# Hybrid layer: top-k indexed attention beside a gated linear recurrence, output projection

A Trainium2 kernel in raw Bass, and a series of changes to it. Each change is traced through the code, then its result is given.

`SCHEDULE` lists the steps of the layer: norms, transposes, projections by weight group, the recurrence in `turn`, the top-k rounds, attention and the output projection. The gpsimd, scalar and vector queues handle their share of each step in that order and the sync queue loads the weight quarters in it, while the tensor queue follows `TENSOR_ORDER`, which spreads the other steps between the eight chunks of each `proj`. Weights arrive in quarters through three `w_raw` slots and are split into `w_hi` and `w_lo` in a ring of six slots. PSUM banks are handed over by `Banks`, whose full count follows all turns in order and whose free counts follow the turns of each bank. All ordering between queues is by hand-counted semaphores, with most counts taken from `Order` objects built on the same schedule.

## The inputs

The reference program's inputs, by name, type and shape:

~~~text
x: float32 [1, 512, 1024]
meta_tokens: float32 [16, 1024]
mix_norm: float32 [1, 1024]
w_in: float32 [1, 1024, 4680]
idx_k_norm_g: float32 [1, 64]
idx_k_norm_b: float32 [1, 64]
attn_out_norm: float32 [1, 512]
hgrn_lb_logits: float32 [2, 512]
hgrn_out_norm: float32 [1, 128]
w_out: float32 [1, 1024, 1024]
final_norm: float32 [1024]
~~~

## The kernel

This version passes the check below. Parts that the changes do not touch are left out, as marked.

~~~python
from contextlib import ExitStack
import numpy as np
import concourse.bass as bass
from concourse import mybir
ACT = mybir.ActivationFunctionType
ALU = mybir.AluOpType
AX = mybir.AxisListType
F32 = mybir.dt.float32
F32R = mybir.dt.float32r
U8 = mybir.dt.uint8
P = 128
SEQ, D, NMETA = 512, 1024, 16
HEADS, HD = 8, 64
AW = HEADS * HD
GH, GK = 4, 128
TILES = SEQ // P
META = TILES
KC = D // P
QUARTERS = 4
KQ = KC // QUARTERS
TOPK = min(256, SEQ // 4)
RAW, RING, PROBS = 3, 6, 4
LEVELS = 7
TOP_OPS = 9
INF_LEVEL = LEVELS
EPS = 1e-6
ATTN_SCALE = HD ** -0.5
IDX_SCALE = (8 ** -0.5) * (64 ** -0.5)
NEG = -1.0e30
TAKEN = -3.0e38
IKW = 72
GROUPS = {
    "hf": (3144, 512, [0, 1, 2, 3, META]),
# ... lines 34 to 45 left out
ORDER = list(GROUPS)
def row_chunk(g, k):
    return (k + KC // 2) % KC if g in ("o0", "o1") else k
# ... lines 49 to 67 left out
PIECES = 7
BLOCKS = [(0, 64, 64, 128), (0, 32, 32, 64), (64, 96, 96, 128)]
def rope_tables():
    half = HD // 4 // 2
    inv = np.float32(500000.0) ** (-np.arange(half, dtype=np.float32) * np.float32(2.0) / np.float32(2 * half))
    pos = np.zeros((P, TILES + 1), np.float32)
    for t in range(TILES):
        pos[:, t] = NMETA + t * P + np.arange(P)
    pos[:NMETA, META] = np.arange(NMETA)
    ang = (pos[:, :, None] * inv.astype(np.float32)).astype(np.float32)
    cos, sin = np.cos(ang.astype(np.float64)), np.sin(ang.astype(np.float64))
    return (np.concatenate([cos, cos], 2).astype(np.float32), np.concatenate([-sin, sin], 2).astype(np.float32))
def schedule():
    s = []
    def proj(g, i):
        s.append(("proj", g, GROUPS[g][2][i]))
    def weights(g, *qs):
        s.extend(("weights", g, q) for q in qs)
    def group(g, between=None):
        units = GROUPS[g][2]
        nxt = ORDER[ORDER.index(g) + 1] if g != ORDER[-1] else None
        between, last = between or {}, len(s)
        for i in range(len(units)):
            if nxt:
                weights(nxt, *[q for q in range(2) if i == max(0, min(q + 1, len(units) - 2))])
            if i == len(units) - 1 and nxt:
                n = len(s) - last
                s.insert(last + (n * 2 // 3 if i else n), ("weights", nxt, 2))
                s.append(("weights", nxt, 3))
            proj(g, i)
            last = len(s)
            s.extend(between.get(i, []))
    def gates(t, hp, levels):
        return [("gate", t, hp, l) for l in levels]
    def turn(t, hp):
        last = (t, hp) == (TILES - 1, 1)
        nt, nhp = (t, 1) if hp == 0 else (t + 1, 0)
        out = [("piece", t, hp, 0)]
        if hp == 1 and not last:
            out += [("kT", nt)]
        out += [("piece", t, hp, 1), ("piece", t, hp, 2)]
        if hp == 0 and t:
            out += [("state", t - 1)]
        out += gates(t, hp, [3, 2, 1, 0, INF_LEVEL])
        if last:
            return out + [("piece", t, hp, j) for j in range(3, PIECES)] + [("out", t), ("mixH", t)]
        if hp == 1:
            out += [("suffix", t)]
        out += [("decay", nt, nhp, 1)]
        for j in range(3, PIECES):
            out += [("piece", t, hp, j)]
            if j < PIECES - 1:
                out += gates(nt, nhp, [LEVELS + 2 - j])
        out += [("decay", nt, nhp, 0)]
        if hp == 0 and t:
            out += [("mixH", t - 1)]
        if hp == 1:
            out += [("out", t)]
        return out
    def index(b):
        return [("index", b, h) for h in range(8)]
    def attend(first, last):
        out = []
        for n in range(first, last):
            b, h = divmod(n, HEADS)
            if b < TILES:
                out.append(("probT", b, h))
# ... lines 135 to 154 left out
    rounds = [(kind, r, b) for r in range(TOPK // 8) for kind in ("find", "take") for b in range(1, TILES)]
    def top(n, steps=()):
        out, steps, n = [], list(steps), min(n, len(rounds))
        for i in range(n):
            out.append(rounds.pop(0))
            out += steps[len(steps) * i // n:len(steps) * (i + 1) // n]
        return out + (steps if n == 0 else [])
    s += [("norm", 0), ("hT", 0, 0)]
    weights("hf", 0)
    s += [("hT", 0, 1), ("norm", 1)]
    weights("hf", 1, 2)
    s += [("hT", 1, 0), ("hT", 1, 1), ("norm", 2)]
    weights("hf", 3)
    s += [("floor", 0)]
    group("hf", {0: [("hT", 2, 0), ("hT", 2, 1), ("norm", 3), ("floor", 1)],
                 1: [("hT", 3, 0), ("hT", 3, 1), ("norm", META), ("gate f", 0)],
                 2: [("gate f", 1), ("hT", META, 0), ("hT", META, 1)], 3: [("gate f", 2), ("gate f", 3)],
                 4: [("gate f", META)]})
    group("ikw", {0: [("ikT",)]})
    logs = [("log", t) for t in GROUPS["hf"][2]]
    group("iq", {0: [logs[0], ("kiT",), ("ropeT", "iq", 1)],
                 1: [logs[1], ("ropeT", "iq", 2)] + index(1),
                 2: [logs[2], ("ropeT", "iq", 3)] + index(2)[0:4]})
    T = TOP_OPS
    group("hi", {0: [logs[3]] + index(2)[4:], 1: [logs[4]] + index(3)[0:4], 2: index(3)[4:], 3: top(T), 4: top(T)})
    group("hq", {0: top(T, [("suffix", META), ("kT", 0)]), 1: top(T, [("state", META)]),
                 2: top(T, [("decay", 0, 0, 1), ("decay", 0, 0, 0)]),
                 3: top(T, gates(0, 0, [6, 5, 4]))})
    group("hg", {0: turn(0, 0), 1: turn(0, 1), 2: turn(1, 0), 3: turn(1, 1)})
    group("ag", {0: turn(2, 0), 1: turn(2, 1), 2: turn(3, 0), 3: turn(3, 1)})
    group("ak", {0: top(T) + [("ropeT", "ak", META)], 1: top(T) + [("ropeT", "ak", 0)],
                 2: top(T) + [("ropeT", "ak", 1)], 3: top(T) + [("ropeT", "ak", 2)], 4: top(96)})
    group("aq", {0: [("biases",), ("ropeT", "ak", 3)], 1: [("ropeT", "aq", 0)], 2: [("ropeT", "aq", 1)], 3: [("ropeT", "aq", 2)]})
    group("av", {0: [("ropeT", "aq", 3), ("meta", 0), ("score", 0, 0), ("score", 0, 1), ("score", 0, 2)],
                 1: attend(0, 7), 2: attend(7, 13), 3: attend(13, 18) + [("mixT", 0, 1)],
                 4: [("mixT", 1, 1)] + attend(18, 22)})
    group("o0", {0: [("mixT", 2, 1)] + attend(22, 26), 1: [("mixT", 3, 1)] + attend(26, 30),
                 2: attend(30, 33) + [("mixA", 3), ("mixT", 3, 0)]})
    group("o1", {1: [("final", 0)], 2: [("final", 1)], 3: [("final", 2), ("final", 3)]})
    return s
SCHEDULE = schedule()
def fill_before(step, part):
    return {"meta": 4, "kiT": 8, "ropeT": 2, "out": 2, "decay": 0.5, "piece": 1, "state": 1, "index": 1, "score": 1,
            "probT": 1, "pv": 1, "metaT": 1, "attn": 1, "mixT": 1, "ikT": 1}.get(step[0], 0)
def tensor_order():
    order, between = [], []
    for step in SCHEDULE:
        if step[0] == "proj":
            _, g, t = step
            needs = {}
            for i, (s, _) in enumerate(between):
                if s[0] == "hT" and (s[1] == t or g in ("hq", "ikw")) or g in ("o0", "o1") and s == ("mixT", t, 1):
                    needs[0] = i + 1
                if g in ("o0", "o1") and s == ("mixT", t, 0):
                    needs[KC // 2] = i + 1
            first = needs.get(0, 0)
            order += between[:first]
            between = between[first:]
            want = np.cumsum([fill_before(*s) for s in between])
            done = 0
            for k in range(KC):
                while k and done < needs.get(k, 0) - first:
                    order.append(between[done])
                    done += 1
                order.append((step, k))
                while done < len(between) and (k == KC - 1 or want[done] * (KC - 1) <= (k + 1) * want[-1]):
                    order.append(between[done])
                    done += 1
            between = []
        else:
            between.append((step, None))
    early = [(("proj", "o1", 0), k) for k in range(KC // 2)]
    order = [o for o in order if o not in early]
    wait = order.index((("mixT", TILES - 1, 0), None))
    return order[:wait] + early + order[wait:] + between
TENSOR_ORDER = tensor_order()
class Order:
    def __init__(self, keys):
        self.keys = list(keys)
        self.n = {k: i for i, k in enumerate(self.keys)}
        assert len(self.n) == len(self.keys), [k for k in self.keys if self.keys.count(k) > 1][:5]
    def at(self, key):
        return self.n[key] + 1
class Banks:
    def __init__(self, full, free, turns):
        self.full, self.free = full, free
        self.order = Order([k for k, _ in turns])
        self.bank = dict(turns)
        seen = {}
        self.turn = {}
        for k, b in turns:
            self.turn[k] = seen.get(b, 0)
            seen[b] = self.turn[k] + 1
    def wait_free(self, eng, key):
        if self.turn[key]:
            eng.wait_ge(self.free[self.bank[key]], self.turn[key])
    def wait_full(self, eng, key):
        eng.wait_ge(self.full, self.order.at(key))
    def wait_freed(self, eng, key):
        eng.wait_ge(self.free[self.bank[key]], self.turn[key] + 1)
    def freed(self, key):
        return self.free[self.bank[key]]
def units():
    return [s[1:] for s in SCHEDULE if s[0] == "proj"]
def hymba_layer(nc, x, meta_tokens, mix_norm, w_in, idx_g, idx_b, attn_g, lb_logits, hgrn_g, w_out,
                final_g, t_ident, t_cos, t_sin, t_sums, t_after, t_kept, t_causal, out):
    with ExitStack() as ctx:
        def sb(name, shape, dt=F32, where=ctx):
            return where.enter_context(nc.sbuf_tensor(name, shape, dt))
        def sem(name):
            return ctx.enter_context(nc.semaphore(name))
# ... lines 266 to 310 left out
        with ExitStack() as r2:
# ... lines 312 to 316 left out
            E = sb("E", [P, LEVELS + 1, 2, P], where=r2)
            q_inf = sb("q_inf", [P, GH, P], where=r2)
            A = sb("A", [P, GH, P], where=r2)
            S = sb("S", [P, GH, GK], where=r2)
            hkT = sb("hkT", [P, GH, P], where=r2)
            k_end = sb("k_end", [P, 512], where=r2)
        with ExitStack() as r2:
            kT = sb("kT", [P, 4, SEQ], where=r2)
            kmT = sb("kmT", [P, 4, 2 * NMETA], where=r2)
            V = sb("V", [P, TILES, 512], where=r2)
# ... lines 327 to 340 left out
        bank = [ctx.enter_context(nc.psum_tensor(f"bank{i}", [P, 512], F32)) for i in range(8)]
# ... lines 342 to 372 left out
        def of(*kinds):
            return [s for s in SCHEDULE if s[0] in kinds]
# ... lines 375 to 389 left out
                mi_turns.append((s, 6))
            if s[0] == "state":
                mi_turns.append((s, 6))
            if s[0] in ("out", "attn"):
                mi_turns.append((s, 7))
        mi = Banks(full["mi"], free["mi"], mi_turns)
        quarters = Order([s[1:] for s in of("weights")])
        def lo_on_pool(n):
            g, q = quarters.keys[n]
            return q == 1 if g == "hf" else q % 2 == 0 if g in ("ikw", "iq") else g not in ("o0", "o1")
        lo_pool = Order([k for i, k in enumerate(quarters.keys) if lo_on_pool(i)])
        lo_dve = Order([k for i, k in enumerate(quarters.keys) if not lo_on_pool(i)])
        used = Order([k for k in quarters.keys if k[1] != QUARTERS - 1])
        def wait_lo(eng, key):
            if key in lo_pool.n:
                eng.wait_ge(s_wlo_pool, lo_pool.at(key))
            else:
                eng.wait_ge(s_wlo_dve, lo_dve.at(key))
        def wait_slot_used(eng, n):
            if n >= RING:
                g, q = quarters.keys[n - RING]
                if q == QUARTERS - 1:
                    pj.wait_full(eng, (g, GROUPS[g][2][-1]))
                else:
                    eng.wait_ge(s_wused, used.at((g, q)))
# ... lines 415 to 436 left out
        yunits = Order([u for u in units() if u[0] in ("o0", "o1")])
        def rows_of(t):
            return NMETA if t == META else P
        def cols_of(t):
            return slice(SEQ, SEQ + NMETA) if t == META else slice(t * P, (t + 1) * P)
        def temp_of(u):
            return temp[0:(rows_of(u[1]) if u[0] == "hf" else P), temps.n[u] % 2, :]
        def f_of(t):
            if t == META:
                return k_end[0:NMETA, :]
            return E[:, :, :, :].rearrange("p l h t -> p (l h t)")[:, t * 512:(t + 1) * 512]
        def wait_temp(eng, u):
            n = temps.n[u]
            if n < 2:
                return
            old = temps.keys[n - 2]
            if old[0] == "hf":
                eng.wait_ge(s_fk, hfs.at(old[1]))
            else:
                pj.wait_freed(eng, old)
        def heads_of(ap, n=HEADS):
            return ap.rearrange("p (h d) -> p h d", h=n)
        block = ctx.enter_context(nc.Block())
        @block.sync
        def _(sp):
            def load_x(t):
                r = rows_of(t)
                n = norms.n[t]
                if n >= 3:
                    tr.wait_full(sp, ("hT", norms.keys[n - 3], 1))
                src = meta_tokens if t == META else x[0, t * P:(t + 1) * P, :]
                sp.dma_start(x_t[0:r, n % 3, :], src).then_inc(s_xin[t], 16)
            def load_w(n):
                g, q = quarters.keys[n]
                c0, width, _ = GROUPS[g]
                w = w_out[0] if g in ("o0", "o1") else w_in[0]
                k0 = row_chunk(g, q * KQ)
                src = w[k0 * P:(k0 + KQ) * P, c0:c0 + width]
                if n >= RAW:
                    wait_lo(sp, quarters.keys[n - RAW])
                sp.dma_start(w_raw[:, n % RAW, :, 0:width], src.rearrange("(k p) c -> p k c", p=P))\
                    .then_inc(s_raw[n % RAW], 16)
            def load_tables():
                sp.dma_start(staged[:, 0:1024], t_sums).then_inc(s_staged, 16)
                sp.dma_start(staged[:, 1024:1152], t_after).then_inc(s_staged, 16)
                sp.dma_start(staged[:, 1152:1152 + 6 * P], t_kept.rearrange("p j t -> p (j t)")).then_inc(s_staged, 16)
                sp.dma_start(cos[:], t_cos).then_inc(s_rot, 16)
                sp.dma_start(sin[:], t_sin).then_inc(s_rot, 16)
                sp.dma_start(bias[0][:], t_causal).then_inc(s_causal, 16)
                sp.dma_start(gcol[:, 0:4], attn_g.rearrange("o (k p) -> p (o k)", p=P),
                              allow_slow_non_contiguous=True).then_inc(s_gcol, 16)
                for k in range(4, 8):
                    sp.dma_start(gcol[:, k:k + 1], hgrn_g.rearrange("o (k p) -> p (o k)", p=P),
                                  allow_slow_non_contiguous=True).then_inc(s_gcol, 16)
            load_x(0)
            load_w(0)
            load_w(1)
            load_x(1)
            load_w(2)
            load_x(2)
            sp.dma_start(logits, lb_logits.rearrange("(o a) c -> o a c", o=1).broadcast_to([P, 2, 512]))\
                .then_inc(s_logits, 16)
            load_w(3)
            load_x(3)
            load_tables()
            load_w(4)
            load_x(META)
            for n in range(5, len(quarters.keys)):
                load_w(n)
                if quarters.keys[n] == ("o0", 0):
                    pj.wait_freed(sp, ("av", META))
                    sp.wait_ge(s_vzero, 2)
                    for h in range(HEADS):
                        sp.dma_start(V_meta[h * NMETA:(h + 1) * NMETA, h * HD:(h + 1) * HD],
                                     v_row[:, h * HD:(h + 1) * HD]).then_inc(s_vm, 16)
                    sp.dma_start(fb[:], final_g.rearrange("(o c) -> o c", o=1).broadcast_to([P, D])).then_inc(s_fb, 16)
                if quarters.keys[n] == ("ikw", 3):
                    tr.wait_full(sp, ("hT", META, 1))
                    sp.dma_start(idx_gb[:, 0, :], idx_g[0:1, :].broadcast_to([P, 64])).then_inc(s_idxg, 16)
                    sp.dma_start(idx_gb[:, 1, :], idx_b[0:1, :].broadcast_to([P, 64])).then_inc(s_idxg, 16)
                if quarters.keys[n] == ("o0", 3):
                    sp.wait_ge(s_mixH, 4)
                    for t in range(TILES):
                        sp.dma_start(y[:, t, :], x[0, t * P:(t + 1) * P, :]).then_inc(s_xres[t], 16)
            for t in range(TILES):
                sp.wait_ge(s_fin, t + 1)
                sp.dma_start(out[0, t * P:(t + 1) * P, :], y[:, t, :]).then_inc(s_out, 16)
            sp.wait_ge(s_out, 16 * TILES)
        @block.gpsimd
        def _(pool):
            steps = [0]
            def link(ins):
                steps[0] += 1
                ins.then_inc(s_p, 1)
                pool.wait_ge(s_p, steps[0])
            def rstd(dst, src, scale, done, r=P, eps=EPS):
                link(pool.tensor_scalar(dst, src, scale, eps, ALU.mult, ALU.add))
                pool.tensor_tensor(dst, dst, mhalf[0:r, 0:dst.shape[1]], ALU.pow).then_inc(done, 1)
            link(pool.memset(mhalf, -0.5))
            pool.memset(A[:, :, :], 0.0).then_inc(s_azero, 1)
            for step in SCHEDULE:
                kind = step[0]
                if kind == "log":
                    t = step[1]
                    r = rows_of(t)
                    pool.wait_ge(s_ghi, hfs.at(t))
                    pool.tensor_tensor(g_lo[0:r, t, :], f_of(t), g_hi[0:r, t, :].bitcast(F32),
                                       ALU.subtract).then_inc(s_glo, 1)
                if kind == "norm":
                    t = step[1]
                    r = rows_of(t)
                    pool.wait_ge(s_sq, norms.at(t))
                    rstd(rs_x[0:r, t:t + 1], sq_x[0:r, t:t + 1], 1.0 / D, s_rstd, r)
                elif kind == "weights" and step[1:] in lo_pool.n:
                    n = quarters.n[step[1:]]
                    width = GROUPS[step[1]][1]
                    pool.wait_ge(s_whi, n + 1)
                    pool.tensor_tensor(w_lo[:, n % RING, :, 0:width], w_raw[:, n % RAW, :, 0:width],
                                       w_hi[:, n % RING, :, 0:width].bitcast(F32), ALU.subtract)\
                        .then_inc(s_wlo_pool, 1)
                elif kind == "ikT":
                    pool.wait_ge(s_ikvar, 1)
                    rstd(ik_rs, ik_var, 1.0 / 64, s_ikrs)
                elif kind == "out":
                    if outs.n[step[1]]:
                        pool.wait_ge(s_mixH, outs.n[step[1]])
                    pool.wait_ge(s_osq, outs.at(step[1]))
                    rstd(rs_h, ms_h, 1.0 / GK, s_ors)
                elif kind == "proj" and step[1:] == ("ak", META):
                    sd.wait_full(pool, ("decay", 3, 1, 0, 1))
                    pool.memset(kmT[:, :, :], 0.0).then_inc(s_vzero, 1)
                    tr.wait_full(pool, ("kT", 3))
                    pool.wait_ge(s_X, gates.at((3, 1, INF_LEVEL)))
                    pool.wait_ge(s_kend, suffixes.at(2))
                    mi.wait_full(pool, ("out", 3))
                    pool.memset(V_meta[:, :], 0.0).then_inc(s_vzero, 1)
                elif kind == "attn":
                    pool.wait_ge(s_asq, attns.at(step[1]))
                    rstd(rs_a, ms_a, 4.0 / AW, s_ars, eps=4.0 * EPS)
                elif kind == "final":
                    t = step[1]
                    pool.wait_ge(s_ysq, finals.at(t))
                    rstd(rs_f[:, t:t + 1], ms_f[:, t:t + 1], 1.0 / D, s_yrs)
        @block.scalar
        def _(act):
            steps = [0]
            def link(ins):
                steps[0] += 1
                ins.then_inc(s_a, 1)
                act.wait_ge(s_a, steps[0])
            act.dma_start(gb[:], mix_norm[0:1, :].broadcast_to([P, D])).then_inc(s_gb, 16)
            act.dma_start(ident[:], t_ident).then_inc(s_ident, 16)
            def weights_hi(g, q):
                n = quarters.n[(g, q)]
                width = GROUPS[g][1]
                wait_slot_used(act, n)
                act.wait_ge(s_raw[n % RAW], 16 * (n // RAW + 1))
                if g in ("o0", "o1"):
                    act.wait_ge(s_gcol, 80)
                    for j in range(KQ):
                        k = row_chunk(g, q * KQ + j)
                        ins = act.activation(w_hi[:, n % RING, j, :], w_raw[:, n % RAW, j, :], ACT.Copy,
                                             scale=gcol[:, k:k + 1])
                else:
                    ins = act.activation(w_hi[:, n % RING, :, 0:width], w_raw[:, n % RAW, :, 0:width], ACT.Copy)
                ins.then_inc(s_whi, 1)
            def unit(g, t):
# ... lines 604 to 608 left out
                if g in ("hf", "hq", "hg", "ag"):
                    wait_temp(act, u)
                    pj.wait_full(act, u)
                    ins = act.activation(temp_of(u), src[0:r, :], ACT.Tanh, scale=0.5)
                    ins.then_inc(pj.freed(u) if g == "hf" else s_tanh, 1)
                elif g == "hi":
                    pj.wait_full(act, u)
                    act.activation(hv[0:r, t, :], src[0:r, :], ACT.Copy).then_inc(pj.freed(u), 1)
                elif g == "av":
                    pj.wait_full(act, u)
                    act.wait_ge(s_mixH, 4)
                    dst = v_row[:, :] if t == META else V[:, t, :]
                    act.activation(dst, src[0:r, :], ACT.Copy).then_inc(pj.freed(u), 1)
                elif g == "ikw":
                    pj.wait_full(act, u)
                    act.activation(ikT[0:IKW, :], src[0:IKW, :], ACT.Copy).then_inc(pj.freed(u), 1)
                else:
                    n = ropes.n[u]
                    if n >= 2:
                        tr.wait_full(act, ("ropeT",) + ropes.keys[n - 2])
                    pj.wait_full(act, u)
                    act.activation(rows[0:r, n % 2, :], src[0:r, :], ACT.Copy).then_inc(pj.freed(u), 1)
            for step in SCHEDULE:
                kind = step[0]
                if kind == "norm":
                    t = step[1]
                    r = rows_of(t)
                    act.wait_ge(s_xin[t], 16)
                    if norms.n[t]:
                        act.wait_ge(s_sq, norms.n[t])
                    act.activation(rows[0:r, :, :].rearrange("p a b -> p (a b)"), x_t[0:r, norms.n[t] % 3, :],
                                   ACT.Square, accum_out=sq_x[0:r, t:t + 1]).then_inc(s_sq, 1)
                elif kind == "floor" and step[1] == 1:
                    act.wait_ge(s_lbexp, 1)
                    act.activation(logits, logits, ACT.Exp).then_inc(s_lb, 1)
                elif kind == "hT":
                    _, t, half = step
                    r = rows_of(t)
                    b = bank[tr.bank[step]]
                    tr.wait_full(act, step)
                    act.activation(hT_hi[:, 4 * half:4 * half + 4, cols_of(t)],
                                   b[:, :].rearrange("p (k t) -> p k t", k=4)[:, :, 0:r], ACT.Copy).then_inc(s_hhi, 1)
# ... lines 651 to 654 left out
                elif kind == "log":
                    t = step[1]
                    r = rows_of(t)
                    if hfs.n[t] == 0:
                        act.wait_ge(s_staged, 48)
                        act.activation(sums[:, :, :].rearrange("p l t -> p (l t)"), staged[:, 0:1024], ACT.Copy)
                        act.activation(after[:], staged[:, 1024:1152], ACT.Copy)
                    act.wait_ge(s_fk, hfs.at(t))
                    link(act.activation(f_of(t), f_of(t), ACT.Ln))
                    act.activation(g_hi[0:r, t, :], f_of(t), ACT.Copy).then_inc(s_ghi, 1)
                elif kind == "ikT":
                    tr.wait_full(act, step)
                    act.activation(ik_row[:, :, :], bank[tr.bank[step]][:, 0:TILES * IKW]
                                   .rearrange("p (t c) -> p t c", t=TILES), ACT.Copy).then_inc(tr.freed(step), 1)
                elif kind == "kiT":
                    tr.wait_full(act, step)
                    act.activation(kiT[:, :], bank[tr.bank[step]][:, :], ACT.Copy).then_inc(tr.freed(step), 1)
                elif kind == "ropeT":
                    _, g, t = step
# ... lines 674 to 783 left out
        def _(dve):
            steps = [0]
            def mark(ins):
                steps[0] += 1
                ins.then_inc(s_v, 1)
                return steps[0]
            def link(ins):
                dve.wait_ge(s_v, mark(ins))
            def over_heads(ap, n=HEADS, d=HD):
                return ap.rearrange("p (h o) -> p h o", o=1).broadcast_to([P, n, d])
            def rope(rot, rot_swapped, c, sn, tmp):
                mark(dve.tensor_tensor(tmp, rot_swapped, sn, ALU.mult))
                dve.wait_ge(s_v, steps[0])
                link(dve.tensor_tensor(rot, rot, c, ALU.mult))
                return dve.tensor_tensor(rot, rot, tmp, ALU.add)
            def silu(u, dst):
                z = temp_of(u)
                dve.wait_ge(s_tanh, silus.at(u))
                dve.scalar_tensor_tensor(out=dst, in0=z, scalar=1.0, in1=bank[pj.bank[u]][:, :], op0=ALU.add,
                                         op1=ALU.mult).then_inc(pj.freed(u), 1)
            last_round = {}
            for step in SCHEDULE:
                kind = step[0]
                if kind == "norm":
# ... lines 808 to 813 left out
                    dve.scalar_tensor_tensor(out=xt, in0=xt, scalar=rs_x[0:r, t:t + 1], in1=gb[0:r, :],
                                             op0=ALU.mult, op1=ALU.mult).then_inc(s_xn, 1)
                elif kind == "floor" and step[1] == 0:
                    dve.wait_ge(s_logits, 16)
                    link(dve.tensor_tensor(lb, logits[:, 0, :], logits[:, 1, :], ALU.max))
                    link(dve.tensor_tensor(logits[:, 0, :], logits[:, 0, :], lb, ALU.subtract))
                    dve.tensor_tensor(logits[:, 1, :], logits[:, 1, :], lb, ALU.subtract).then_inc(s_lbexp, 1)
                elif kind == "floor":
                    dve.wait_ge(s_lb, 1)
# ... lines 823 to 845 left out
                        if g in ("o0", "o1"):
                            k = row_chunk(g, q * KQ + j)
                            ins = dve.scalar_tensor_tensor(out=w_lo[slot], in0=raw, scalar=gcol[:, k:k + 1], in1=hi,
                                                           op0=ALU.mult, op1=ALU.subtract)
                        else:
                            ins = dve.tensor_tensor(w_lo[slot], raw, hi, ALU.subtract)
                    ins.then_inc(s_wlo_dve, 1)
                elif kind == "proj":
                    g, t = u = step[1:]
                    if g == "hq":
                        silu(u, hqT[:, t, :])
                    elif g == "hg":
                        silu(u, mixH[:, t, :])
                    elif g == "ag":
                        silu(u, mixA[:, t, :])
                    elif g in ("iq", "ak", "aq"):
                        r = rows_of(t)
                        pj.wait_freed(dve, u)
                        v = rows[0:r, ropes.n[u] % 2, :].rearrange("p (h a two k) -> p h a two k", h=HEADS, a=4, two=2)
# ... lines 865 to 870 left out
                        tmp = swapped[0:r, :].rearrange("p (h two k) -> p h two k", h=HEADS, two=2)
                        rope(rot, rev, c, sn, tmp).then_inc(s_rope, 1)
                    elif g in ("o0", "o1"):
                        half = int(g == "o1")
                        pj.wait_full(dve, u)
                        if not half:
                            dve.wait_ge(s_xres[t], 16)
                        yt = y[:, t, half * 512:(half + 1) * 512]
                        dve.tensor_tensor(yt, yt, bank[pj.bank[u]][:, :], ALU.add).then_inc(pj.freed(u), 1)
                elif kind == "gate f":
                    t = step[1]
                    r = rows_of(t)
                    z = temp_of(("hf", t))
                    pj.wait_freed(dve, ("hf", t))
                    link(dve.tensor_tensor(z, z, half_span[0:r, :], ALU.mult))
                    link(dve.tensor_tensor(f_of(t), z, middle[0:r, :], ALU.add))
                    dve.tensor_scalar(hk[0:r, t, :], f_of(t), -1.0, 1.0, ALU.mult, ALU.add).then_inc(s_fk, 1)
                elif kind == "ikT":
                    dve.wait_ge(s_staged, 48)
                    dve.tensor_copy(kept[:, :, :].rearrange("p j t -> p (j t)"), staged[:, 1152:1152 + 6 * P])\
                        .then_inc(s_kept, 1)
                    dve.wait_ge(s_rot, 32)
                    dve.wait_ge(s_causal, 16)
                    tr.wait_freed(dve, step)
                    key, two, sq = ik_row[:, :, 0:64], ik_two[:, :, 0, :], ik_two[:, :, 1, :]
                    per_tile = [P, TILES, 64]
# ... lines 897 to 899 left out
                    link(dve.tensor_tensor(sq, two, two, ALU.mult))
                    dve.tensor_reduce(ik_var, sq, AX.X, ALU.add).then_inc(s_ikvar, 1)
                    link(dve.tensor_scalar(idxw[:, :, :], ik_row[:, :, 64:72], IDX_SCALE, None, ALU.mult))
                    dve.wait_ge(s_ikrs, 1)
# ... lines 904 to 915 left out
                elif kind == "index":
# ... lines 917 to 921 left out
                    if h == 0:
                        dve.tensor_scalar(bias[b][:, :], rel[:, n % 2, 0:w], wgt, None, ALU.mult).then_inc(s_acc, 1)
                    else:
                        dve.wait_ge(s_acc, n)
                        dve.scalar_tensor_tensor(out=bias[b][:, :], in0=rel[:, n % 2, 0:w], scalar=wgt, in1=bias[b][:, :],
                                                 op0=ALU.mult, op1=ALU.add).then_inc(s_acc, 1)
                    if h == 7:
                        dve.wait_ge(s_acc, n + 1)
# ... lines 930 to 957 left out
                        def halves(ap):
                            return ap.rearrange("p h (b two m) -> p h b two m", two=2, m=1 << l)
# ... lines 960 to 1053 left out
        def _(pe):
            pe.wait_ge(s_ident, 16)
            ready = set()
            def transposes(step, sources, width=P):
                b = bank[tr.bank[step]]
                tr.wait_free(pe, step)
                for i, src in enumerate(sources):
                    r, c = src.shape
                    ins = pe.transpose(b[0:c, width * i:width * i + r], src, ident[0:r, 0:r])
                ins.then_inc(full["tr"], 1)
# ... lines 1064 to 1103 left out
            for step, part in TENSOR_ORDER:
# ... lines 1105 to 1123 left out
                elif kind == "kT":
                    t = step[1]
                    pe.wait_ge(s_fk, hfs.at(t))
                    transposes(step, [hk[:, t, j * P:(j + 1) * P] for j in range(4)])
                elif kind == "index":
                    _, b, h = step
                    sd.wait_free(pe, step)
                    tr.wait_freed(pe, ("ropeT", "iq", b))
                    tr.wait_freed(pe, ("kiT",))
                    lanes = slice(64 * (h % 2), 64 * (h % 2) + 64)
                    w = (b + 1) * P
                    pe.matmul(bank[sd.bank[step]][:, 0:w], qiT[lanes, h // 2, (b - 1) * P:b * P], kiT[lanes, 0:w],
                              start=True, stop=True).then_inc(full["sd"], 1)
                elif kind == "decay":
                    _, t, hp, half = step
                    pe.wait_ge(s_glo, hfs.at(t))
                    m = sums[:, 4 * half:4 * half + 4, :].rearrange("p l t -> p (l t)")
                    for i in range(2):
# ... lines 1142 to 1145 left out
                        pe.matmul(b[:, :], g_hi[:, t, c], m, start=True, stop=False)
                        pe.matmul(b[:, :], g_lo[:, t, c], m, start=False, stop=True).then_inc(full["sd"], 1)
                elif kind == "suffix":
                    t = step[1]
# ... lines 1150 to 1165 left out
                elif kind == "piece":
                    _, t, hp, j = step
                    b = bank[mi.bank[step]]
                    mi.wait_free(pe, step)
                    if j == 0:
                        tr.wait_freed(pe, ("kT", t))
                        for h in (2 * hp, 2 * hp + 1):
                            pj.wait_freed(pe, ("hq", h))
                    else:
                        pe.wait_ge(s_X, gates.at((t, hp, 5 if j == 1 else 6 - j)))
                    for i in range(2):
                        h = 2 * hp + i
                        if j == 0:
                            ins = pe.matmul(b[:, i * P:(i + 1) * P], hkT[:, h, :], hqT[:, h, t * P:(t + 1) * P],
                                            start=True, stop=True)
                        elif j == 1:
                            for s0, s1, t0, t1 in BLOCKS:
                                e = E[:, 6 if s1 == 64 else 5, i, :]
                                ins = pe.matmul(b[s0:s1, i * P + t0:i * P + t1], e[:, s0:s1], e[:, t0:t1],
# ... lines 1185 to 1189 left out
                elif kind == "out":
                    t = step[1]
                    pe.wait_ge(s_X, gates.at((t, 1, INF_LEVEL)))
                    mi.wait_freed(pe, ("piece", t, 1, PIECES - 1))
                    prev = states.keys[outs.n[t]]
                    mi.wait_freed(pe, ("state", prev))
                    mi.wait_free(pe, step)
                    for h in range(GH):
# ... lines 1198 to 1201 left out
                elif kind == "meta":
                    b = step[1]
                    tr.wait_freed(pe, ("ropeT", "ak", META))
                    tr.wait_freed(pe, ("ropeT", "aq", b))
                    mi.wait_free(pe, step)
                    for j in range(4):
# ... lines 1208 to 1210 left out
                elif kind == "score":
                    _, b, h = step
                    tr.wait_freed(pe, ("ropeT", "ak", b))
                    sd.wait_free(pe, step)
                    lanes = slice(64 * (h % 2), 64 * (h % 2) + 64)
                    w = (b + 1) * P
                    pe.matmul(bank[sd.bank[step]][:, 0:w], qT[lanes, h // 2, b * P:(b + 1) * P], kT[lanes, h // 2, 0:w],
                              start=True, stop=True).then_inc(full["sd"], 1)
                elif kind == "probT":
                    _, b, h = step
                    pe.wait_ge(s_exp, scores.at((b, h)))
                    transposes(step, [prob[:, h % PROBS, j * P:(j + 1) * P] for j in range(b + 1)])
                elif kind == "pv":
                    _, b, h = step
                    n = probTs.n[(b, h)]
                    tr.wait_freed(pe, ("probT", b, h))
                    if h == 0:
                        mi.wait_free(pe, ("attn", b))
# ... lines 1229 to 1253 left out
def program(nc, arrays, out_shape):
    aps = []
    for name, a in arrays.items():
        aps.append(nc.dram_tensor(name, a.shape, mybir.dt.from_np(a.dtype), kind="ExternalInput").ap())
    aps.append(nc.dram_tensor("out_0_dram", out_shape, F32, kind="ExternalOutput").ap())
    hymba_layer(nc, *aps)
_INS = ["x", "meta_tokens", "mix_norm", "w_in", "idx_k_norm_g", "idx_k_norm_b", "attn_out_norm",
# ... lines 1261 to 1275 left out
~~~

## The check

Each version is built for the chip and then run in the instruction-level simulator with its race detector on. The run must end, and the outputs must be finite and agree with the reference within bounds. A version can fail by a data race (a PSUM bank conflict among them), a semaphore race, a deadlock, NaN or inf, wrong values, a read of memory that it has not written, or a refusal by the build. The simulator fills memory that was never written with NaN and refuses most reads of bytes that still belong to an earlier tile.

## Change 1, to the kernel above

~~~diff
--- before.py
+++ after.py
@@ -88,8 +88,8 @@
         nxt = ORDER[ORDER.index(g) + 1] if g != ORDER[-1] else None
         between, last = between or {}, len(s)
         for i in range(len(units)):
-            if nxt:
-                weights(nxt, *[q for q in range(2) if i == max(0, min(q + 1, len(units) - 2))])
+            if i == max(0, len(units) - 2) and nxt:
+                weights(nxt, 0, 1)
             if i == len(units) - 1 and nxt:
                 n = len(s) - last
                 s.insert(last + (n * 2 // 3 if i else n), ("weights", nxt, 2))
@@ -106,23 +106,22 @@
         if hp == 1 and not last:
             out += [("kT", nt)]
         out += [("piece", t, hp, 1), ("piece", t, hp, 2)]
-        if hp == 0 and t:
-            out += [("state", t - 1)]
-        out += gates(t, hp, [3, 2, 1, 0, INF_LEVEL])
         if last:
             return out + [("piece", t, hp, j) for j in range(3, PIECES)] + [("out", t), ("mixH", t)]
-        if hp == 1:
-            out += [("suffix", t)]
-        out += [("decay", nt, nhp, 1)]
+        out += [("decay", nt, nhp, 1)] + [("suffix", t)] * (hp == 1)
         for j in range(3, PIECES):
             out += [("piece", t, hp, j)]
             if j < PIECES - 1:
                 out += gates(nt, nhp, [LEVELS + 2 - j])
         out += [("decay", nt, nhp, 0)]
+        if hp == 1:
+            out += [("out", t)]
+        out += gates(nt, nhp, [3, 2, 1, 0])
+        if hp == 1:
+            out += [("state", t)]
+        out += gates(nt, nhp, [INF_LEVEL])
         if hp == 0 and t:
             out += [("mixH", t - 1)]
-        if hp == 1:
-            out += [("out", t)]
         return out
     def index(b):
         return [("index", b, h) for h in range(8)]
@@ -179,7 +178,7 @@
     group("hi", {0: [logs[3]] + index(2)[4:], 1: [logs[4]] + index(3)[0:4], 2: index(3)[4:], 3: top(T), 4: top(T)})
     group("hq", {0: top(T, [("suffix", META), ("kT", 0)]), 1: top(T, [("state", META)]),
                  2: top(T, [("decay", 0, 0, 1), ("decay", 0, 0, 0)]),
-                 3: top(T, gates(0, 0, [6, 5, 4]))})
+                 3: top(T, gates(0, 0, [6, 5, 4, 3, 2, 1, 0, INF_LEVEL]))})
     group("hg", {0: turn(0, 0), 1: turn(0, 1), 2: turn(1, 0), 3: turn(1, 1)})
     group("ag", {0: turn(2, 0), 1: turn(2, 1), 2: turn(3, 0), 3: turn(3, 1)})
     group("ak", {0: top(T) + [("ropeT", "ak", META)], 1: top(T) + [("ropeT", "ak", 0)],
@@ -852,7 +851,14 @@
                     ins.then_inc(s_wlo_dve, 1)
                 elif kind == "proj":
                     g, t = u = step[1:]
-                    if g == "hq":
+                    if g == "hf":
+                        r = rows_of(t)
+                        z = temp_of(u)
+                        pj.wait_freed(dve, u)
+                        link(dve.tensor_tensor(z, z, half_span[0:r, :], ALU.mult))
+                        link(dve.tensor_tensor(f_of(t), z, middle[0:r, :], ALU.add))
+                        dve.tensor_scalar(hk[0:r, t, :], f_of(t), -1.0, 1.0, ALU.mult, ALU.add).then_inc(s_fk, 1)
+                    elif g == "hq":
                         silu(u, hqT[:, t, :])
                     elif g == "hg":
                         silu(u, mixH[:, t, :])
@@ -877,14 +883,6 @@
                             dve.wait_ge(s_xres[t], 16)
                         yt = y[:, t, half * 512:(half + 1) * 512]
                         dve.tensor_tensor(yt, yt, bank[pj.bank[u]][:, :], ALU.add).then_inc(pj.freed(u), 1)
-                elif kind == "gate f":
-                    t = step[1]
-                    r = rows_of(t)
-                    z = temp_of(("hf", t))
-                    pj.wait_freed(dve, ("hf", t))
-                    link(dve.tensor_tensor(z, z, half_span[0:r, :], ALU.mult))
-                    link(dve.tensor_tensor(f_of(t), z, middle[0:r, :], ALU.add))
-                    dve.tensor_scalar(hk[0:r, t, :], f_of(t), -1.0, 1.0, ALU.mult, ALU.add).then_inc(s_fk, 1)
                 elif kind == "ikT":
                     dve.wait_ge(s_staged, 48)
                     dve.tensor_copy(kept[:, :, :].rearrange("p j t -> p (j t)"), staged[:, 1152:1152 + 6 * P])\
@@ -1172,7 +1170,7 @@
                         for h in (2 * hp, 2 * hp + 1):
                             pj.wait_freed(pe, ("hq", h))
                     else:
-                        pe.wait_ge(s_X, gates.at((t, hp, 5 if j == 1 else 6 - j)))
+                        pe.wait_ge(s_X, gates.at((t, hp, min(6 - j + 1, 5))))
                     for i in range(2):
                         h = 2 * hp + i
                         if j == 0:
~~~

The change moves the later gates, `state` and `out` steps within the turns, loads two weight quarters together, computes the forget gate at the `hf` `proj` step, and alters the `piece` wait on `s_X`. Two things are to be checked: whether `half_span` and `middle` are written before the vector queue first reads them, and whether the `s_X` wait covers the `E` level each `piece` reads.

The new `hf` branch computes `z * half_span + middle`, with `z` the `Tanh` of the projection. Both tables describe the forget gate's lower bound, which needs `act.activation(logits, logits, ACT.Exp)`. That `Exp` belongs to `("floor", 1)`, and vector's branch for the same step opens with `dve.wait_ge(s_lb, 1)`. Vector's `("floor", 0)` branch writes only `lb` and `logits`.

`SCHEDULE` holds `("floor", 0)`, then `proj` of `("hf", 0)`, then that unit's list, which ends in `("floor", 1)`. Vector walks it in order, so its first `link(dve.tensor_tensor(z, z, half_span[0:r, :], ALU.mult))` is issued one floor step too early. `pj.wait_freed(dve, u)` covers `z` alone. Nor has `mixH` its own data by then: `silu(u, mixH[:, t, :])` belongs to `hg`. The multiply reads bytes never written.

For `piece`, j = 1 reads levels 6 and 5 and waits for level 5, the later of the two. For j = 2 to 6 the awaited level becomes 5, 4, 3, 2, 1. Pieces begin in `hg`, long after the read in `hf`.

Verdict: it reads memory that it has not written, or goes out of bounds.

Result: the version read memory that it had not written, or went out of bounds.

~~~text
RuntimeError: Attempt to read data for sbuf tensor mixH (id: 23) accessed memory that's uninitialized
~~~

## Change 2, to the kernel above

This one passes the check and is taken as given; a later change starts from it.

~~~diff
--- before.py
+++ after.py
@@ -88,8 +88,8 @@
         nxt = ORDER[ORDER.index(g) + 1] if g != ORDER[-1] else None
         between, last = between or {}, len(s)
         for i in range(len(units)):
-            if nxt:
-                weights(nxt, *[q for q in range(2) if i == max(0, min(q + 1, len(units) - 2))])
+            if i == max(0, len(units) - 2) and nxt:
+                weights(nxt, 0, 1)
             if i == len(units) - 1 and nxt:
                 n = len(s) - last
                 s.insert(last + (n * 2 // 3 if i else n), ("weights", nxt, 2))
@@ -106,23 +106,22 @@
         if hp == 1 and not last:
             out += [("kT", nt)]
         out += [("piece", t, hp, 1), ("piece", t, hp, 2)]
-        if hp == 0 and t:
-            out += [("state", t - 1)]
-        out += gates(t, hp, [3, 2, 1, 0, INF_LEVEL])
         if last:
             return out + [("piece", t, hp, j) for j in range(3, PIECES)] + [("out", t), ("mixH", t)]
-        if hp == 1:
-            out += [("suffix", t)]
-        out += [("decay", nt, nhp, 1)]
+        out += [("decay", nt, nhp, 1)] + [("suffix", t)] * (hp == 1)
         for j in range(3, PIECES):
             out += [("piece", t, hp, j)]
             if j < PIECES - 1:
                 out += gates(nt, nhp, [LEVELS + 2 - j])
         out += [("decay", nt, nhp, 0)]
+        if hp == 1:
+            out += [("out", t)]
+        out += gates(nt, nhp, [3, 2, 1, 0])
+        if hp == 1:
+            out += [("state", t)]
+        out += gates(nt, nhp, [INF_LEVEL])
         if hp == 0 and t:
             out += [("mixH", t - 1)]
-        if hp == 1:
-            out += [("out", t)]
         return out
     def index(b):
         return [("index", b, h) for h in range(8)]
@@ -163,11 +162,10 @@
     weights("hf", 0)
     s += [("hT", 0, 1), ("norm", 1)]
     weights("hf", 1, 2)
-    s += [("hT", 1, 0), ("hT", 1, 1), ("norm", 2)]
+    s += [("hT", 1, 0), ("hT", 1, 1), ("norm", 2), ("floor", 0)]
     weights("hf", 3)
-    s += [("floor", 0)]
     group("hf", {0: [("hT", 2, 0), ("hT", 2, 1), ("norm", 3), ("floor", 1)],
-                 1: [("hT", 3, 0), ("hT", 3, 1), ("norm", META), ("gate f", 0)],
+                 1: [("hT", 3, 0), ("hT", 3, 1), ("gate f", 0), ("norm", META)],
                  2: [("gate f", 1), ("hT", META, 0), ("hT", META, 1)], 3: [("gate f", 2), ("gate f", 3)],
                  4: [("gate f", META)]})
     group("ikw", {0: [("ikT",)]})
@@ -179,7 +177,7 @@
     group("hi", {0: [logs[3]] + index(2)[4:], 1: [logs[4]] + index(3)[0:4], 2: index(3)[4:], 3: top(T), 4: top(T)})
     group("hq", {0: top(T, [("suffix", META), ("kT", 0)]), 1: top(T, [("state", META)]),
                  2: top(T, [("decay", 0, 0, 1), ("decay", 0, 0, 0)]),
-                 3: top(T, gates(0, 0, [6, 5, 4]))})
+                 3: top(T, gates(0, 0, [6, 5, 4, 3, 2, 1, 0, INF_LEVEL]))})
     group("hg", {0: turn(0, 0), 1: turn(0, 1), 2: turn(1, 0), 3: turn(1, 1)})
     group("ag", {0: turn(2, 0), 1: turn(2, 1), 2: turn(3, 0), 3: turn(3, 1)})
     group("ak", {0: top(T) + [("ropeT", "ak", META)], 1: top(T) + [("ropeT", "ak", 0)],
@@ -194,8 +192,8 @@
     return s
 SCHEDULE = schedule()
 def fill_before(step, part):
-    return {"meta": 4, "kiT": 8, "ropeT": 2, "out": 2, "decay": 0.5, "piece": 1, "state": 1, "index": 1, "score": 1,
-            "probT": 1, "pv": 1, "metaT": 1, "attn": 1, "mixT": 1, "ikT": 1}.get(step[0], 0)
+    return {"meta": 4, "kiT": 8, "ropeT": 2, "suffix": 0, "kT": 0, "decay": 0.5, "out": 2, "gate": 0,
+            "mixH": 0, "hT": 0, "log": 0, "find": 0, "take": 0}.get(step[0], 1)
 def tensor_order():
     order, between = [], []
     for step in SCHEDULE:
@@ -557,10 +555,8 @@
                 elif kind == "ikT":
                     pool.wait_ge(s_ikvar, 1)
                     rstd(ik_rs, ik_var, 1.0 / 64, s_ikrs)
-                elif kind == "out":
-                    if outs.n[step[1]]:
-                        pool.wait_ge(s_mixH, outs.n[step[1]])
-                    pool.wait_ge(s_osq, outs.at(step[1]))
+                elif kind == "mixH":
+                    pool.wait_ge(s_osq, mixHs.at(step[1]))
                     rstd(rs_h, ms_h, 1.0 / GK, s_ors)
                 elif kind == "proj" and step[1:] == ("ak", META):
                     sd.wait_full(pool, ("decay", 3, 1, 0, 1))
@@ -638,7 +634,7 @@
                         act.wait_ge(s_sq, norms.n[t])
                     act.activation(rows[0:r, :, :].rearrange("p a b -> p (a b)"), x_t[0:r, norms.n[t] % 3, :],
                                    ACT.Square, accum_out=sq_x[0:r, t:t + 1]).then_inc(s_sq, 1)
-                elif kind == "floor" and step[1] == 1:
+                elif kind == "floor" and step[1] == 0:
                     act.wait_ge(s_lbexp, 1)
                     act.activation(logits, logits, ACT.Exp).then_inc(s_lb, 1)
                 elif kind == "hT":
@@ -1172,7 +1168,7 @@
                         for h in (2 * hp, 2 * hp + 1):
                             pj.wait_freed(pe, ("hq", h))
                     else:
-                        pe.wait_ge(s_X, gates.at((t, hp, 5 if j == 1 else 6 - j)))
+                        pe.wait_ge(s_X, gates.at((t, hp, min(6 - j + 1, 5))))
                     for i in range(2):
                         h = 2 * hp + i
                         if j == 0:
~~~

## Change 3, on top of change 2

~~~diff
--- before.py
+++ after.py
@@ -162,10 +162,11 @@
     weights("hf", 0)
     s += [("hT", 0, 1), ("norm", 1)]
     weights("hf", 1, 2)
-    s += [("hT", 1, 0), ("hT", 1, 1), ("norm", 2), ("floor", 0)]
+    s += [("hT", 1, 0), ("hT", 1, 1), ("norm", 2)]
     weights("hf", 3)
+    s += [("floor", 0)]
     group("hf", {0: [("hT", 2, 0), ("hT", 2, 1), ("norm", 3), ("floor", 1)],
-                 1: [("hT", 3, 0), ("hT", 3, 1), ("gate f", 0), ("norm", META)],
+                 1: [("hT", 3, 0), ("hT", 3, 1), ("norm", META), ("gate f", 0)],
                  2: [("gate f", 1), ("hT", META, 0), ("hT", META, 1)], 3: [("gate f", 2), ("gate f", 3)],
                  4: [("gate f", META)]})
     group("ikw", {0: [("ikT",)]})
@@ -192,8 +193,8 @@
     return s
 SCHEDULE = schedule()
 def fill_before(step, part):
-    return {"meta": 4, "kiT": 8, "ropeT": 2, "suffix": 0, "kT": 0, "decay": 0.5, "out": 2, "gate": 0,
-            "mixH": 0, "hT": 0, "log": 0, "find": 0, "take": 0}.get(step[0], 1)
+    return {"meta": 4, "kiT": 8, "ropeT": 2, "out": 2, "decay": 0.5, "piece": 1, "state": 1, "index": 1, "score": 1,
+            "probT": 1, "pv": 1, "metaT": 1, "attn": 1, "mixT": 1, "ikT": 1}.get(step[0], 0)
 def tensor_order():
     order, between = [], []
     for step in SCHEDULE:
@@ -555,8 +556,10 @@
                 elif kind == "ikT":
                     pool.wait_ge(s_ikvar, 1)
                     rstd(ik_rs, ik_var, 1.0 / 64, s_ikrs)
-                elif kind == "mixH":
-                    pool.wait_ge(s_osq, mixHs.at(step[1]))
+                elif kind == "out":
+                    if outs.n[step[1]]:
+                        pool.wait_ge(s_mixH, outs.n[step[1]])
+                    pool.wait_ge(s_osq, outs.at(step[1]))
                     rstd(rs_h, ms_h, 1.0 / GK, s_ors)
                 elif kind == "proj" and step[1:] == ("ak", META):
                     sd.wait_full(pool, ("decay", 3, 1, 0, 1))
@@ -634,7 +637,7 @@
                         act.wait_ge(s_sq, norms.n[t])
                     act.activation(rows[0:r, :, :].rearrange("p a b -> p (a b)"), x_t[0:r, norms.n[t] % 3, :],
                                    ACT.Square, accum_out=sq_x[0:r, t:t + 1]).then_inc(s_sq, 1)
-                elif kind == "floor" and step[1] == 0:
+                elif kind == "floor" and step[1] == 1:
                     act.wait_ge(s_lbexp, 1)
                     act.activation(logits, logits, ACT.Exp).then_inc(s_lb, 1)
                 elif kind == "hT":
~~~

The change restores the earlier `floor` and `norm` order, the `fill_before` table, the `Exp` at the second `floor` step, and the gpsimd `rs_h` computation at `out`, while keeping the reordered turns. Two things are to be checked: whether each gpsimd wait on `s_mixH` counts only `mixH` steps that can finish before it, and whether the `Exp` of `logits` falls between `s_lbexp` and the `s_lb` wait.

`outs.n[t]` is t, so gpsimd does not wait for `s_mixH` at `("out", 0)` and waits for `s_mixH` counts 1, 2 and 3 at tiles 1 to 3. One increment belongs to each tile, as `act.wait_ge(s_mixH, 4)` for four tiles shows. `("mixH", t - 1)` closes `turn(t, 0)` and `("out", t)` stands in `turn(t, 1)`; for tile 3 the `last` branch still puts `("out", 3)` before `("mixH", 3)`. `("mixH", t - 1)` needs the `rs_h` that gpsimd made at `("out", t - 1)`, already behind it. Every awaited count can therefore arrive, and it arrives before `rstd` overwrites `rs_h`.

Vector's `("floor", 0)` links the subtract on `logits[:, 0, :]`, so that one is complete before the subtract on `logits[:, 1, :]` increments `s_lbexp`. Scalar's `Exp` of `logits`, at `("floor", 1)`, waits for `s_lbexp` at 1 and increments `s_lb`; vector waits for that count on entering its own `("floor", 1)`. `("floor", 0)` stands before group `hf` and `("floor", 1)` after its first `proj`, so subtract, `Exp` and use follow one another.

The restored `fill_before` shifts `TENSOR_ORDER` under the reordered turns. In `turn(1, 0)` and `turn(3, 0)`, the lists ahead of the last `proj` of `hg` and `ag`, the weight step of quarter 2 is inserted after 12 of 18 steps, behind every `piece` and `decay`. No tensor step of these lists stands behind scalar's wait on `s_wused`.

Verdict: it passes the check.

Result: the version passed the check.

## Change 4, to the kernel above

~~~diff
--- before.py
+++ after.py
@@ -21,7 +21,7 @@
 TOPK = min(256, SEQ // 4)
 RAW, RING, PROBS = 3, 6, 4
 LEVELS = 7
-TOP_OPS = 9
+TOP_OPS = 8
 INF_LEVEL = LEVELS
 EPS = 1e-6
 ATTN_SCALE = HD ** -0.5
@@ -86,16 +86,15 @@
     def group(g, between=None):
         units = GROUPS[g][2]
         nxt = ORDER[ORDER.index(g) + 1] if g != ORDER[-1] else None
-        between, last = between or {}, len(s)
+        between = between or {}
         for i in range(len(units)):
-            if nxt:
-                weights(nxt, *[q for q in range(2) if i == max(0, min(q + 1, len(units) - 2))])
+            if i == max(0, len(units) - 2) and nxt:
+                weights(nxt, 0, 1)
             if i == len(units) - 1 and nxt:
-                n = len(s) - last
-                s.insert(last + (n * 2 // 3 if i else n), ("weights", nxt, 2))
-                s.append(("weights", nxt, 3))
+                weights(nxt, 2)
             proj(g, i)
-            last = len(s)
+            if i == len(units) - 1 and nxt:
+                weights(nxt, 3)
             s.extend(between.get(i, []))
     def gates(t, hp, levels):
         return [("gate", t, hp, l) for l in levels]
~~~

The change lowers `TOP_OPS` to 8 and places the next group's weight steps at fixed points around the last two `proj` steps. Two things are to be checked: whether every `wait_slot_used` and `wait_lo` in the new order rests on work the other queues can reach, and whether `top(96)` takes all remaining `find` and `take` rounds before `biases`.

With `RING` 6 and four quarters a group, quarters 0 and 1 of the next group reuse the slots of quarters 2 and 3 of the group before the current one, whose projections are past. Quarters 2 and 3 reuse the current group's quarters 0 and 1, which its last `proj` releases. `("weights", nxt, 2)` now stands directly before that `proj`. Whatever `tensor_order` places ahead of its second chunk therefore lies before the weight step, and scalar has issued its share already. Quarter 3 follows the `proj`, ahead of that unit's list. `wait_lo` makes load n await the split of quarter n - 3, an earlier step whose own load came before. No wait rests on work behind itself.

`TOPK` is 128, so `rounds` holds 16 × 2 × 3 = 96 entries. `top(T)` runs twice in `hi`, four times in `hq` and four times in `ak`, taking 80. `top(96)` takes `min(96, 16)`, the remaining 16, at the last `ak` unit; `("biases",)` follows in `aq`. Every round is taken before it.

Verdict: it passes the check.

Result: the version passed the check.

## Change 5, to the kernel above

~~~diff
--- before.py
+++ after.py
@@ -194,8 +194,8 @@
     return s
 SCHEDULE = schedule()
 def fill_before(step, part):
-    return {"meta": 4, "kiT": 8, "ropeT": 2, "out": 2, "decay": 0.5, "piece": 1, "state": 1, "index": 1, "score": 1,
-            "probT": 1, "pv": 1, "metaT": 1, "attn": 1, "mixT": 1, "ikT": 1}.get(step[0], 0)
+    return {"meta": 4, "kiT": 8, "ropeT": 2, "suffix": 0, "kT": 0, "decay": 0.5, "out": 2, "gate": 0,
+            "mixH": 0, "hT": 0, "log": 0, "find": 0, "take": 0}.get(step[0], 1)
 def tensor_order():
     order, between = [], []
     for step in SCHEDULE:
@@ -396,7 +396,7 @@
         quarters = Order([s[1:] for s in of("weights")])
         def lo_on_pool(n):
             g, q = quarters.keys[n]
-            return q == 1 if g == "hf" else q % 2 == 0 if g in ("ikw", "iq") else g not in ("o0", "o1")
+            return q % 2 == 1 if g == "hf" else q % 2 == 0 if g in ("ikw", "iq") else g not in ("o0", "o1")
         lo_pool = Order([k for i, k in enumerate(quarters.keys) if lo_on_pool(i)])
         lo_dve = Order([k for i, k in enumerate(quarters.keys) if not lo_on_pool(i)])
         used = Order([k for k in quarters.keys if k[1] != QUARTERS - 1])
~~~

The change gives steps unlisted in `fill_before` a weight of 1, which shifts `TENSOR_ORDER`, and moves the last `hf` quarter's `w_lo` computation to gpsimd. Two things are to be checked: whether no tensor step waits on a queue itself held by `s_wused` from a later `proj` chunk, and whether `s_wlo_pool` and `s_wlo_dve` counts match the quarters each engine computes.

Scalar, at `("weights", nxt, 2)`, waits on `s_wused` for the second chunk of the group's last `proj`, because `RING` 6 reuses the current quarter 0. The step sits two thirds into the list before that `proj`. A tensor step from the remaining third could close a circle if placed after chunk 0, which needs 7 × its running weight ≤ the total. The weight step now counts 1 itself. In `aq` and, apart from rounds of weight 0, in `ak` the weights are 1, 2, 1: `ropeT` has 3 of 4 and lands after chunk 5. In `hq` the second `decay` has 2 of 3, after chunk 4; in `iq` the fifth `index` has 8 of 12, after chunk 4; in `turn(1, 0)` the fifth piece has 7.5 of 11, after chunk 4. At the start, `("hT", 1, 0)` has 3 of 6 and follows chunk 3, whose quarters 0 and 1 scalar has already converted. No circle forms.

`lo_pool`, `lo_dve` and `wait_lo` rest on one predicate. Gpsimd takes `hf` quarters 1 and 3 as counts 1 and 2 of `s_wlo_pool`; vector takes 0 and 2 as counts 1 and 2 of `s_wlo_dve`. Counts and work agree.

Verdict: it passes the check.

Result: the version passed the check.
